# A change to a kernel

A Trainium2 kernel in raw Bass. Each change is traced through the code before it is run; then its result is given, and at the end why.

## The inputs

From the reference program:

~~~python
D_MODEL = 1024
BATCH = 1
SEQ = 512
DEPTH = 1
GRID_W = 64
CTX_LEN = 256
ATTN_HEADS = 4
ATTN_QK_DIM = 64
ATTN_V_DIM = 2 * ATTN_QK_DIM
ATTN_WIDTH = ATTN_HEADS * ATTN_V_DIM
QKV_WIDTH = 3 * ATTN_WIDTH
AXIS_DIM = ATTN_QK_DIM // 2
ROPE_THETA = 10000.0
Q_BLOCK = 128
POOL_WIDTH = D_MODEL - ATTN_WIDTH
POOL_WINDOWS = (2, 4, 8, 16)
N_POOL_GROUPS = len(POOL_WINDOWS)
POOL_GROUP = POOL_WIDTH // N_POOL_GROUPS
IN_WIDTH = QKV_WIDTH + POOL_WIDTH
N_EXPERTS = 64
TOP_K = 8
N_GROUPS = 8
TOPK_GROUPS = 4
EXPERT_DIM = 256
SHARED_DIM = 256
ROUTED_SCALE = 2.5
EXPERT_BLOCK = 256
EPS = 1e-6
kernel_name = "hybrid_diffattn_pool_moe_dit_layer"
_drawn_inputs = setup_inputs
def setup_inputs(seed: int = 0) -> dict:
    key = jax.random.key(seed)
    ks = jax.random.split(key, 32)
    f32 = jnp.float32
    L, D, E, F, FS = DEPTH, D_MODEL, N_EXPERTS, EXPERT_DIM, SHARED_DIM
    def nrm(k, shape, scale=1.0):
        return jax.random.normal(k, shape, f32) * scale
    def gain(k, shape, s=0.05):
        return 1.0 + s * jax.random.normal(k, shape, f32)
    return {
        "x": nrm(ks[0], (BATCH, SEQ, D)),
        "c": nrm(ks[1], (BATCH, D)),
        "ctx": nrm(ks[2], (BATCH, CTX_LEN, D)),
        "c_ctx": nrm(ks[3], (D,)),
        "w_ada": nrm(ks[4], (L, D, 6 * D), D ** -0.5),
        "b_ada": nrm(ks[5], (L, 6 * D), 0.01),
        "g_pre_mix": gain(ks[6], (L, D)),
        "g_post_mix": gain(ks[7], (L, D)),
        "g_pre_ffn": gain(ks[8], (L, D)),
        "g_post_ffn": gain(ks[9], (L, D)),
        "w_in": nrm(ks[10], (L, D, IN_WIDTH), D ** -0.5),
        "lambda_q1": nrm(ks[11], (L, ATTN_QK_DIM), 0.1),
        "lambda_k1": nrm(ks[12], (L, ATTN_QK_DIM), 0.1),
        "lambda_q2": nrm(ks[13], (L, ATTN_QK_DIM), 0.1),
        "lambda_k2": nrm(ks[14], (L, ATTN_QK_DIM), 0.1),
        "g_subln": gain(ks[15], (L, ATTN_V_DIM)),
        "w_pool": nrm(ks[16], (L, N_POOL_GROUPS, POOL_GROUP, POOL_GROUP), POOL_GROUP ** -0.5),
        "b_pool": nrm(ks[17], (L, POOL_WIDTH), 0.01),
        "pool_scale": gain(ks[18], (L, POOL_WIDTH), 0.1),
        "w_out": nrm(ks[19], (L, D, D), D ** -0.5),
        "w_router": nrm(ks[20], (L, D, E), D ** -0.5),
        "router_bias": nrm(ks[21], (L, E), 0.01),
        "w_e_gate": nrm(ks[22], (L, E, D, F), D ** -0.5),
        "w_e_up": nrm(ks[23], (L, E, D, F), D ** -0.5),
        "w_e_down": nrm(ks[24], (L, E, F, D), F ** -0.5),
        "w_sh_gate": nrm(ks[25], (L, D, FS), D ** -0.5),
        "w_sh_up": nrm(ks[26], (L, D, FS), D ** -0.5),
        "w_sh_down": nrm(ks[27], (L, FS, D), FS ** -0.5),
    }
def setup_inputs(seed=0):
    import zlib
    import numpy as np
    out = dict(_drawn_inputs(seed))
    spreads = {}
    factors = {}
    for name, (base, spread) in spreads.items():
        noise = np.random.default_rng([zlib.crc32(name.encode()), seed]).standard_normal(out[name].shape)
        drawn = base * np.exp(spread * noise) if base else spread * noise
        out[name] = __import__('jax').numpy.asarray(drawn.astype(out[name].dtype))
    for name, factor in factors.items():
        out[name] = (out[name] * factor).astype(out[name].dtype)
    return out
~~~

## The kernel

This version passes the check below. Parts that the changes do not touch are left out, as marked.

~~~python
from contextlib import ExitStack
import concourse.bass as bass
import numpy as np
from concourse import mybir
F32 = mybir.dt.float32
F32R = mybir.dt.float32r
I32 = mybir.dt.int32
U32 = mybir.dt.uint32
ALU = mybir.AluOpType
ACT = mybir.ActivationFunctionType
AX = mybir.AxisListType.X
P = 128
D = 1024
KD = D // P
T = 512
NT = T // P
CTX = 256
NC_ = CTX // P
KEYS = CTX + T
NKEY = KEYS // P
HEADS = 4
E = 64
TOPK = 8
F = 256
FJ = F // P
GRID_W = 64
EPS = 1e-6
LAM_INIT = 0.2
SCALE = 64 ** -0.5
ROUTED_SCALE = 2.5
WINDOWS = (2, 4, 8, 16)
FAR = 8192.0
NE = E + 1
SUB = 64
MAXB = 128
PAIRS = MAXB // 2
FIRST_KS = 3
CW = KD * F
EW = 3 * CW
IOTA = 128
MAGIC = 12582912.0
PAD = 8
TP = T + 2 * PAD
NB = 6
ADDED = 2
C_ID = 0
C_EPS = C_ID + P
FIRST = C_EPS + 1
C_TRI = FIRST
C_ONE = C_TRI + P
C_IOTA = C_ONE + P
C_JLT = C_IOTA + IOTA
C_TOK = C_JLT + 64
C_U = C_TOK + NT
C_HALF = C_U + 1
C_LO = C_HALF + 1
C_FAC = C_LO + P
C_QUART = C_FAC + 64
NCONST = C_QUART + 1
# ... lines 60 to 89 left out
def build(nc, a, hbuf, sums, out):
    with ExitStack() as ctx:
        def sb(name, shape, dt=F32):
            return ctx.enter_context(nc.sbuf_tensor(name, shape, dt))
        def sem(name):
            return ctx.enter_context(nc.semaphore(name))
# ... lines 96 to 110 left out
        with ExitStack() as first:
            def sb1(name, shape, dt=F32):
                return first.enter_context(nc.sbuf_tensor(name, shape, dt))
# ... lines 114 to 118 left out
        with ExitStack() as second:
            def sb2(name, shape, dt=F32):
                return second.enter_context(nc.sbuf_tensor(name, shape, dt))
# ... lines 122 to 124 left out
        with ExitStack() as third:
            def sb3(name, shape, dt=F32):
                return third.enter_context(nc.sbuf_tensor(name, shape, dt))
            acc = sb3("acc", [P, 2, NT, D])
            fscr = sb3("fscr", [P, D])
        psum = ctx.enter_context(nc.psum_tensor("psum", [P, 4096], F32))
        pp = [psum[:, 1024 * i:1024 * i + 1024] for i in range(4)]
# ... lines 132 to 201 left out
        sg = rows[:, 2048:2304]
# ... lines 203 to 252 left out
        s_w = sem("gate_up_arrived")
# ... lines 254 to 299 left out
        s_sh_st = [sem(f"shared_rows_stored{i}") for i in range(NT)]
# ... lines 301 to 312 left out
        s_cdn = sem("down_copied")
        s_gt = [sem(f"gathered{i}") for i in range(2)]
        s_x1b = sem("mixed_rows_loaded")
        s_xte = sem("block_transposed")
        s_raw = sem("slot_tokens_kept")
        s_sel2 = sem("slot_tokens_by_quarter")
        s_gu = sem("gate_up")
        s_sil = sem("block_silu")
        s_hm = sem("hidden")
        s_ht = sem("hidden_transposed")
        s_hte = sem("hidden_evacuated")
        s_dn = sem("down")
        s_yev = sem("down_evacuated")
# ... lines 326 to 339 left out
        NSMALL = 8
        HALF_ROWS = (4, 6, 7, 9, 11, 12, 14, 16)
        UNITS = NT * HEADS
        OUT_POOL = [(j, n) for j in range(HEADS, KD) for n in range(2)]
        def kp(w, n):
            return w.rearrange("(p k) n -> p k n", k=n)
        @block.sync
        def _(sp):
# ... lines 348 to 375 left out
            def load_gate_up(n):
                srcs = ((a["w_e_gate"][0, n - 1], a["w_e_up"][0, n - 1]) if n else (a["w_sh_gate"][0], a["w_sh_up"][0]))
                for u, src in enumerate(srcs):
                    o = (n % NB) * EW + u * CW
                    sp.dma_start(wring[:, o:o + CW], src.rearrange("(p k) f -> p (k f)", k=KD)).then_inc(s_wg[n % NB], 16)
            def load_down(n):
                src = a["w_e_down"][0, n - 1] if n else a["w_sh_down"][0]
                o = (n % NB) * EW + 2 * CW
                sp.dma_start(wring[:, o:o + CW], src.rearrange("(p j) n -> p (j n)", j=FJ)).then_inc(s_wd[n % NB], 16)
            def load(n):
                load_gate_up(n)
                load_down(n)
            def gate_up_arrived(n):
                sp.wait_ge(s_wg[n % NB], 32 * (n // NB + 1))
                sp.sem_inc(s_w, 1)
            def down_arrived(n):
                sp.wait_ge(s_wd[n % NB], 16 * (n // NB + 1))
                sp.sem_inc(s_wdn, 1)
            def arrived(n):
                gate_up_arrived(n)
                down_arrived(n)
            def last_gate_up_of(n):
                return sp.value_load(ltab[0:1, n - 1:n], min_val=NT + 1, max_val=PAIRS + NT)
            def last_down_of(n):
                return last_gate_up_of(n) + 1
# ... lines 401 to 430 left out
            for n in range(NB, NE):
# ... lines 432 to 434 left out
                if n == NB:
                    sp.wait_ge(s_gu, NT)
                else:
                    if n == NB + 1:
                        sp.wait_ge(s_tab, 1)
                    sp.wait_ge(s_gu, last_gate_up_of(n - NB))
                load_gate_up(n)
                if n == NB + 1:
                    sp.wait_ge(s_dn, NT)
                if n > NB + 1:
                    sp.wait_ge(s_dn, last_down_of(n - 1 - NB))
                if n > NB:
                    load_down(n - 1)
            gate_up_arrived(NE - 2)
            down_arrived(NE - 3)
            sp.wait_ge(s_dn, last_down_of(NE - 1 - NB))
            load_down(NE - 1)
            down_arrived(NE - 2)
            arrived(NE - 1)
            sp.wait_ge(s_dn, last_down_of(NE - NB))
            for t in range(ADDED, NT):
                sp.wait_ge(s_mixed[t], 16)
# ... lines 457 to 466 left out
        def _(pool):
# ... lines 468 to 487 left out
            def gather(p, q, set_by):
                pool.wait_ge(s_gi, set_by)
                pool.sem_inc(s_pgo, 1)
                for s in range(4):
                    pool.indirect_dma_start(xg[q][:, 256 * s:256 * s + 256], None, hrows,
                                            bass.IndirectOffsetOnAxis(gidx[:, q, s:s + 1].bitcast(U32), 0),
                                            bounds_check=4 * T - 1, oob_is_err=False).then_inc(s_gt[q], 16)
            def scatter(p, q, rows_of_pair, indices_set):
                pool.wait_ge(s_si, indices_set)
                pool.sem_inc(s_pgo, 1)
                pool.indirect_dma_start(sums, bass.IndirectOffsetOnAxis(sidx[:, q:q + 1].bitcast(U32), 0),
                                        rows_of_pair, None, bounds_check=2 * T - 1, oob_is_err=False,
                                        compute_op=ALU.add).then_inc(s_scat, 16)
            def score_of_selected(t):
                pool.wait_ge(s_e8, t + 1)
                pool.tensor_tensor(weq[:, t], weq[:, t], sct[:, t:t + 1, :].to_broadcast([P, TOPK, E]), ALU.mult)\
                    .then_inc(s_wq, 1)
# ... lines 505 to 510 left out
            gather(0, 0, 1)
            pool.wait_ge(s_sh_st[0], 16)
            gather(1, 1, 1)
            pool.wait_ge(s_sum0, 16)
            pool.wait_ge(s_adre, 8)
            scatter(-3, 0, arow[:, 3], 1)
            for t in range(NT):
                pool.wait_ge(s_sh_st[t], 16)
            nb = pool.value_load(ntab[0:1, 0:1], min_val=E, max_val=MAXB - 1)
            pairs = pool.snap((nb + 1) // 2)
# ... lines 521 to 546 left out
        def _(act):
            order = [0]
            def then(ins):
                order[0] += 1
                ins.then_inc(s_ca, 1)
                act.wait_ge(s_ca, order[0])
# ... lines 553 to 557 left out
            act.wait_ge(s_c, 32)
            act.activation(sc2.rearrange("p k s -> p s k"), c2, ACT.Silu).then_inc(s_silc, 1)
            for t in range(NC_ + NT):
                if t == 0:
# ... lines 562 to 568 left out
            def keep_turned(t):
                act.wait_ge(s_tp, t + 1)
                dst = hcT[:, :, t * P:(t + 1) * P] if t < NC_ else hxT[:, :, (t - NC_) * P:(t - NC_ + 1) * P]
                act.copy(dst, pp[t % 2][:, :].rearrange("p (k t) -> p k t", k=KD)).then_inc(s_tev, 1)
# ... lines 573 to 594 left out
            def exponentials(u, s):
                if s == 0:
                    if u >= 3:
                        act.wait_ge(s_aTp, u - 2)
                    act.wait_ge(s_nmx, u + 1)
                c0 = 2 * KEYS * (u % 2) + KEYS * s
                act.activation(e12[u % 3][:, s, :], psum[:, c0:c0 + KEYS], ACT.Exp, bias=nmx[:, u % 2, s:s + 1],
                               scale=SCALE, accum_out=lsum[:, u, s:s + 1]).then_inc(s_exp, 1)
            def keep_probabilities(u):
                act.wait_ge(s_aTp, u + 1)
                if u >= 2:
                    act.wait_ge(s_o, u - 1)
                act.copy(aT[:, u % 2].rearrange("p (b c) q -> p b (c q)", b=2),
                         pp[3].rearrange("p (b n) -> p b n", b=2)[:, :, 0:KEYS // 2]).then_inc(s_aTe, 1)
            def keep_head_rows(u):
                t, h = divmod(u, HEADS)
                act.wait_ge(s_o, u + 1)
                act.activation(oall[:, t, h, :], pp[3][:, KEYS // 2:512], ACT.Copy, scale=rl[:, u, 0:1])\
                   .then_inc(s_oe, 1)
            def head_squares(u):
                t, h = divmod(u, HEADS)
                act.wait_ge(s_oe, u + 1)
                act.activation(junk[:, (u % 2) * P:(u % 2) * P + P], oall[:, t, h, :], ACT.Square,
                               accum_out=ossq[:, u:u + 1]).then_inc(s_osq, 1)
                if u:
                    act.wait_ge(s_osq, u)
# ... lines 621 to 632 left out
            def keep_heads_turned(t):
                act.wait_ge(s_oT, t + 1)
                if t >= 2:
                    act.wait_ge(s_y, t - 1)
                act.activation(headT[:, t % 2], pp[2][:, 512 * (t % 2):512 * (t % 2) + 512]
                               .rearrange("p (h q) -> p h q", h=HEADS), ACT.Copy, scale=gsub8).then_inc(s_cat, 1)
            def y_rms(t):
                act.wait_ge(s_y, t + 1)
                then(act.activation(junk, pp[t % 2], ACT.Square, accum_out=yssq[:, t:t + 1]))
                act.activation(yrst[:, t:t + 1], yssq[:, t:t + 1], ACT.Sqrt, scale=1.0 / D,
                               bias=cst[:, C_EPS:C_EPS + 1]).then_inc(s_yrs, 1)
            def h_rms(t):
                act.wait_ge(s_x1, t + 1)
                then(act.activation(junk, xres[:, t, :], ACT.Square, accum_out=hssq[:, t:t + 1]))
                act.activation(hrst[:, t:t + 1], hssq[:, t:t + 1], ACT.Sqrt, scale=1.0 / D,
                               bias=cst[:, C_EPS:C_EPS + 1]).then_inc(s_hrs, 1)
            def keep_h_turned(t):
                act.wait_ge(s_htp, t + 1)
                act.copy(hTt[t], pp[3].rearrange("p (k t) -> p k t", k=KD)).then_inc(s_hte0, 1)
            def logit_exponentials(t):
                act.wait_ge(s_lg, t + 1)
                act.activation(rt[:, 0, t * E:(t + 1) * E], pp[3][:, 0:E], ACT.Exp, scale=-1.0).then_inc(s_lge, 1)
            def table_of(func):
                then(act.activation(vec[:, 188:189], cst[:, C_EPS:C_EPS + 1], func))
            def shared_silu(n):
                act.wait_ge(s_gu, n + 1)
                if n:
                    act.wait_ge(s_hm, n)
                act.activation(sg_sh, pp[2][:, 512 * (n % 2):512 * (n % 2) + F], ACT.Silu).then_inc(s_sil, 1)
            def shared_keep(n):
                act.wait_ge(s_ht, n + 1)
                if n >= 2:
                    act.wait_ge(s_dn, n - 1)
                act.copy(hT_sh[:, n % 2], pp[1][:, 512:512 + F].rearrange("p (j q) -> p j q", j=FJ)).then_inc(s_hte, 1)
            def shared_rows(n):
                act.wait_ge(s_dn, n + 1)
                if n == 1:
                    act.wait_ge(s_mixed[2], 16)
                if n == 2:
                    act.wait_ge(s_tm, NT)
                act.copy(ysh[n], pp[3 if n == 2 else 0]).then_inc(s_yev, 1)
                act.wait_ge(s_yev, n + 1)
                act.dma_start(sums[n * P:(n + 1) * P, :], ysh[n]).then_inc(s_sh_st[n], 16)
            def place_distances(c):
                act.wait_ge(s_slo, 1)
                if c == 2:
                    act.wait_ge(s_mixed[3], 16)
                for k in range(TOPK):
                    last = act.activation(pick[c][:, k, :], cst[:, C_LO:C_LO + P], ACT.Abs,
                                          bias=nslo[:, c * TOPK + k:c * TOPK + k + 1], scale=1.0)
                then(last)
            def pick_places(c):
                act.activation(pick[c], pick[c], ACT.Relu, bias=cst[:, C_ONE:C_ONE + 1], scale=-1.0).then_inc(s_pick, 1)
            def down_weights(p):
                e = act.value_load(tab[0:1, bass.ds(p * 2 + 3, 1)], min_val=0, max_val=E - 1)
                return e, act.snap(((e + 1) % NB) * EW + 2 * CW)
            def copy_down(e, w0):
                act.wait_ge(s_wdn, e + 2)
                for j in range(FJ):
                    act.copy(cur_d[:, j, :], wring[:, bass.ds(w0 + j * D, D)]).then_inc(s_cdn, 1)
            def gather_index(p, q):
                act.wait_ge(s_xte, p - 1)
                act.copy(gidx[:, q, :], slot_g[:, bass.ds((p + 1) * 4, 4)]).then_inc(s_gi, 1)
            def scatter_index(p, q):
                act.copy(sidx[:, q:q + 1], slot_idx[:, bass.ds(p + 1, 1)]).then_inc(s_si, 1)
            keep_heads_turned(0)
# ... lines 699 to 714 left out
            table_of(ACT.Sqrt)
            keep_h_turned(2)
            y_rms(3)
            h_rms(3)
            table_of(ACT.Exp)
            logit_exponentials(2)
            table_of(ACT.Silu)
            act.wait_ge(s_h, NT)
            shared_silu(0)
            keep_h_turned(3)
            table_of(ACT.Exp)
            logit_exponentials(3)
            table_of(ACT.Silu)
            shared_silu(1)
            shared_keep(0)
            shared_silu(2)
            shared_keep(1)
            place_distances(2)
            shared_rows(0)
            pick_places(2)
            place_distances(3)
            pick_places(3)
            shared_keep(2)
            shared_silu(3)
            shared_rows(1)
            shared_keep(3)
            shared_rows(2)
            shared_rows(3)
            act.wait_ge(s_idx, 1)
            act.wait_ge(s_tab, 1)
            act.sem_inc(s_cdn, FJ)
            nb = act.value_load(ntab[0:1, 0:1], min_val=E, max_val=MAXB - 1)
            pairs = act.snap((nb + 1) // 2)
            for n in range(1, NT):
                act.wait_ge(s_sh_st[n], 16)
            def keep_y(n, q, scattered):
                act.wait_ge(s_dn, n)
                act.wait_ge(s_scat, scattered)
                act.copy(ysb[:, q], pp[q]).then_inc(s_yev, 1)
            with act.Fori(0, pairs, 2) as i:
                for q in range(2):
                    gather_index(i + (q + 2), q)
                    e, w0 = down_weights(i + q)
                    act.wait_ge(s_gu, i + (q + NT + 1))
                    act.activation(sg, pp[2][:, 512 * q:512 * q + F], ACT.Silu).then_inc(s_sil, 1)
                    keep_y(i + (q + NT + 1), 1 - q, i * 16 + (16 * q + 16))
                    scatter_index(i + (q - 1), 1 - q)
                    copy_down(e, w0)
            turns = act.snap((pairs + 1) // 2)
            n_down = act.snap(turns * 2 + (NT + 1))
            n_scattered = act.snap(turns * 32 + 16)
            keep_y(n_down, 1, n_scattered)
            scatter_index(turns * 2 - 1, 1)
            table_of(ACT.Sqrt)
            act.wait_ge(s_routed, 1)
            for t in range(NT):
                act.dma_start(acc[:, 1, t, :], sums[T + t * P:T + (t + 1) * P, :]).then_inc(s_yin[t][1], 16)
            for t in range(NT):
                act.wait_ge(s_comb, t + 1)
                then(act.activation(fscr[:], acc[:, 0, t, :], ACT.Square, accum_out=fssq[:, t:t + 1]))
                act.activation(frst[:, t:t + 1], fssq[:, t:t + 1], ACT.Sqrt, scale=1.0 / D,
                               bias=cst[:, C_EPS:C_EPS + 1]).then_inc(s_frs, 1)
        @block.tensor
        def _(pe):
            pe.wait_ge(s_cst, 16)
            pe.wait_ge(s_silc, 1)
            def ada_rows(kk):
                pe.wait_ge(s_wa[kk], 16)
                if kk == 0:
                    pe.wait_ge(s_ad0, 1)
                cols = wa[kk // 2][:, kk % 2, :].rearrange("p (r q h k) -> p r h k q", r=2, h=2, k=4)
                for n in range(4):
                    last = pe.matmul(pp[2][32 * n:32 * n + 2, 0:512].rearrange("s (k q) -> s k q", k=4), sc2[:, kk, :],
                                     cols[:, n // 2, n % 2], start=(kk == 0), stop=(kk == KD - 1))
                return last
            def turn(t):
                pe.wait_ge(s_xn, t + 1)
                if t >= 2:
                    pe.wait_ge(s_tev, t - 1)
                for k in range(KD):
                    turned = pe.transpose(pp[t % 2][:, k * P:(k + 1) * P], xn[:, t % 4, k, :], ident)
                turned.then_inc(s_tp, 1)
# ... lines 797 to 806 left out
            for n in range(22):
# ... lines 808 to 812 left out
                for k in range(KD):
# ... lines 814 to 819 left out
                    elif n < 16:
                        c0 = (n - 4) * P if n < 12 else 1536 + (n - 12) * P
                        o, l, r = bank, w_in[:, k, c0:c0 + P], hxT[:, k, :]
                    else:
                        i = n - 16
                        l = hcT[:, k, i * P:(i + 1) * P] if i < NC_ else hxT[:, k, (i - NC_) * P:(i - NC_ + 1) * P]
                        o, r = bank, w_in[:, k, 1024:1536]
                    last = pe.matmul(o, l, r, start=(k == 0), stop=(k == KD - 1))
                last.then_inc(s_ip, 1)
            def pool_products():
                pe.wait_ge(s_wpool, 16)
                for g in range(4):
                    pe.wait_ge(s_pd, g + 1)
                    pe.matmul(pp[2 + g // 2][:, 512 * (g % 2):512 * (g % 2) + 512], wpool[:, g, :], pT[:, g, :],
                              start=True, stop=True).then_inc(s_pm, 1)
            def modulation_rows():
                pe.wait_ge(s_small, 16 * NSMALL)
                pe.wait_ge(s_poolout, 4)
                for cc in range(8):
                    if cc % 4 == 0:
                        pe.wait_ge(s_part[cc // 4], KD)
                    if cc >= 2:
                        pe.wait_ge(s_adre, cc - 1)
                    pe.matmul(pp[3][:, 512 * (cc % 2):512 * (cc % 2) + 512], ones, part[:, 512 * cc:512 * cc + 512],
                              start=True, stop=True).then_inc(s_adr, 1)
# ... lines 845 to 862 left out
            def turn_probabilities(u):
                pe.wait_ge(s_a, u + 1)
                if u:
                    pe.wait_ge(s_aTe, u)
                else:
                    pe.wait_ge(s_adre, 8)
                for c in (3, 4, 5, 0, 1, 2):
                    if c == 0 and u:
                        pe.wait_ge(s_oe, u)
                    o0 = c // 3 * 512 + c % 3 * P
                    last = pe.transpose(pp[3][:, o0:o0 + P], e12[u % 3][:, 0, c * P:(c + 1) * P], ident)
                last.then_inc(s_aTp, 1)
            def attend(u):
                pe.wait_ge(s_aTe, u + 1)
                for c in range(NKEY):
                    last = pe.matmul(pp[3][:, KEYS // 2:512], aT[:, u % 2, c, :],
                                     vv[:, c, u % HEADS * P:(u % HEADS + 1) * P], start=(c == 0), stop=(c == NKEY - 1))
                last.then_inc(s_o, 1)
            def out_pool(t, terms):
                if t >= 2:
                    pe.wait_ge(s_yk, t - 1)
                for j, n in terms:
                    pe.matmul(pp[t % 2][:, 512 * n:512 * n + 512], poolT[:, j - HEADS, t * P:(t + 1) * P],
                              w_out[:, j, 512 * n:512 * n + 512], start=(j == HEADS), stop=False)
            def turn_heads(t):
                if t == 0:
                    pe.wait_ge(s_ors, 1)
                pe.wait_ge(s_on, t + 1)
                if t >= 2:
                    pe.wait_ge(s_cat, t - 1)
                for h in range(HEADS):
                    o0 = 512 * (t % 2) + h * P
                    last = pe.transpose(pp[2][:, o0:o0 + P], oall[:, t, h, :], ident)
                last.then_inc(s_oT, 1)
            def out_heads(t, js):
                pe.wait_ge(s_cat, t + 1)
                for j in js:
                    for n in range(2):
                        last = pe.matmul(pp[t % 2][:, 512 * n:512 * n + 512], headT[:, t % 2, j, :],
                                         w_out[:, j, 512 * n:512 * n + 512], start=False, stop=(j == HEADS - 1))
                if js[-1] == HEADS - 1:
                    last.then_inc(s_y, 1)
            def turn_h(t):
                pe.wait_ge(s_h, t + 1)
                if t:
                    pe.wait_ge(s_lge, t)
                else:
                    pe.wait_ge(s_oe, UNITS)
                for k in range(KD):
                    last = pe.transpose(pp[3][:, k * P:(k + 1) * P],
                                        y1[:, t % 2, k:D:KD], ident)
                last.then_inc(s_htp, 1)
            def logits(t):
                if t == 0:
                    pe.wait_ge(s_wr, 16)
                pe.wait_ge(s_hte0, t + 1)
                for k in range(KD):
                    last = pe.matmul(pp[3][:, 0:E], hTt[t][:, k, :], w_r[:, k, :], start=(k == 0), stop=(k == KD - 1))
                last.then_inc(s_lg, 1)
# ... lines 922 to 925 left out
            for k in range(1, UNITS + 2):
# ... lines 927 to 930 left out
                elif k == UNITS - 1:
                    pe.wait_ge(s_exp, 2 * (UNITS - 1))
                    pe.wait_ge(s_wout, 16)
                    out_pool(0, OUT_POOL[0:2])
                else:
                    out_pool(0, OUT_POOL[2 + 3 * (k - UNITS):5 + 3 * (k - UNITS)])
                if k >= 2:
# ... lines 938 to 958 left out
            def ranks():
                pe.wait_ge(s_sel, NT)
                o = pp[3][:, 0:(NT + 1) * E].rearrange("p (c e) -> p c e", c=NT + 1)
                before = cst[:, C_TRI:C_TRI + P]
                def later(c):
                    return selt[:, c:c + 1, :].to_broadcast([P, NT - c, E])
                pe.matmul(o[:, 0, :], before, selt[:, 0, :], start=True, stop=True)
                pe.matmul(o[:, 1:, :], ones, later(0), start=True, stop=False)
                pe.matmul(o[:, 1:NT, :], before, selt[:, 1:, :], start=False, stop=False)
                for c in range(1, NT):
                    last = pe.matmul(o[:, c + 1:, :], ones, later(c), start=False, stop=(c == NT - 1))
                last.then_inc(s_rk, 1)
            def table_rows():
                pe.wait_ge(s_bt, 1)
                pe.matmul(pp[1][0:1, 0:P], btab[:, 0:1], ident, start=True, stop=True).then_inc(s_btr, 1)
            def slot_table(c):
                pe.wait_ge(s_ab, c + 1)
                if c >= 2:
                    pe.wait_ge(s_pick, c - 1)
                for k in range(TOPK):
                    last = pe.matmul(pp[3][:, 0:2 * PAIRS], pick[c][:, k, :],
                                     place2[c % 2][:, k].rearrange("p v b -> p (v b)"),
                                     start=(c == 0 and k == 0), stop=(c == NT - 1 and k == TOPK - 1))
                last.then_inc(s_tm, 1)
            def quarters():
                pe.wait_ge(s_raw, 1)
                for s in range(4):
                    for c in range(4):
                        last = pe.matmul(pp[2][32 * c:32 * c + 32, PAIRS * s:PAIRS * s + PAIRS],
                                         cst[:, C_ID + 32 * s:C_ID + 32 * s + 32], vraw[:, 0:PAIRS],
                                         start=True, stop=True)
                last.then_inc(s_sel2, 1)
            def shared_gate_up(n, ks):
                if n == 0:
                    pe.wait_ge(s_w, 1)
                pe.wait_ge(s_hte0, n + 1)
                if n >= 2:
                    pe.wait_ge(s_hm, n - 1)
                o = pp[2][:, 512 * (n % 2):512 * (n % 2) + 512].rearrange("p (s f) -> p s f", s=2)
                w = wring[:, 0:2 * CW].rearrange("p (s k f) -> p s k f", s=2, k=KD)
                for k in ks:
                    last = pe.matmul(o, hTt[n][:, k, :], w[:, :, k, :], start=(k == 0), stop=(k == KD - 1))
                if ks[-1] == KD - 1:
                    last.then_inc(s_gu, 1)
            def shared_hidden(n):
                pe.wait_ge(s_hm, n + 1)
                if n:
                    pe.wait_ge(s_hte, n)
                for j in range(FJ):
                    last = pe.transpose(pp[1][:, 512 + j * P:512 + (j + 1) * P], hmid_sh[:, j:F:FJ], ident)
                last.then_inc(s_ht, 1)
            def shared_down(n):
                pe.wait_ge(s_hte, n + 1)
                if n == 2:
                    pe.wait_ge(s_raw, 1)
                elif n:
                    pe.wait_ge(s_yev, min(n, 2))
                o = pp[3 if n == 2 else 0]
                pe.wait_ge(s_wdn, 1)
                w = wring[:, 2 * CW:3 * CW].rearrange("p (j n) -> p j n", j=FJ)
                for m in range(2):
                    for j in range(FJ):
                        last = pe.matmul(o[:, 512 * m:512 * m + 512], hT_sh[:, n % 2, j, :],
                                         w[:, j, 512 * m:512 * m + 512], start=(j == 0), stop=(j == FJ - 1))
                last.then_inc(s_dn, 1)
            def weights_of(p):
                e = pe.value_load(tab[0:1, bass.ds(p * 2 + 2, 1)], min_val=0, max_val=E - 1)
                return e, pe.snap(((e + 1) % NB) * EW)
            def gate_up(p, q, w0):
                w = wring[:, bass.ds(w0, 2 * CW)].rearrange("p (u k f) -> p u k f", u=2, k=KD)
                pe.wait_ge(s_cgu, p * 2 + 1)
                for k in range(KD):
                    if k == FIRST_KS:
                        pe.wait_ge(s_cgu, p * 2 + 2)
                    for g in range(2):
                        last = pe.matmul(pp[2][SUB * g:SUB * g + SUB, 512 * q:512 * q + 2 * F]
                                         .rearrange("p (u f) -> p u f", u=2),
                                         xT[:, q, k, SUB * g:SUB * g + SUB], cur_g[:, :, k, :] if g else w[:, :, k, :],
                                         start=(k == 0), stop=(k == KD - 1))
                last.then_inc(s_gu, 1)
            def down(copied, q, e, w0):
                pe.wait_ge(s_wdn, e + 2)
                for j in range(FJ):
                    pe.wait_ge(s_cdn, copied + j)
                    for m in range(2):
                        for g in range(2):
                            last = pe.matmul(pp[q][SUB * g:SUB * g + SUB, 512 * m:512 * m + 512],
                                             hTb[:, j, SUB * g:SUB * g + SUB],
                                             cur_d[:, j, 512 * m:512 * m + 512] if g else
                                             wring[:, bass.ds(w0 + (2 * CW + j * D + 512 * m), 512)],
                                             start=(j == 0), stop=(j == FJ - 1))
                last.then_inc(s_dn, 1)
            def turn_hidden(q):
                for j in range(FJ):
                    last = pe.transpose(pp[3][:, 512 * q + j * P:512 * q + (j + 1) * P], hmid[:, j:F:FJ], ident)
                last.then_inc(s_ht, 1)
            shared_gate_up(0, range(KD))
            shared_gate_up(1, range(0, 2))
            turn_h(3)
            shared_gate_up(1, range(2, 4))
            logits(3)
            shared_gate_up(1, range(4, KD))
            shared_hidden(0)
            shared_gate_up(2, range(0, 3))
            ranks()
            shared_gate_up(2, range(3, KD))
            shared_hidden(1)
            shared_down(0)
            shared_gate_up(3, range(0, 3))
            slot_table(0)
            shared_gate_up(3, range(3, 4))
            shared_hidden(2)
            slot_table(1)
            slot_table(2)
            table_rows()
            slot_table(3)
            shared_gate_up(3, range(4, 5))
            quarters()
            shared_gate_up(3, range(5, KD))
            shared_down(1)
            shared_down(2)
            shared_hidden(3)
            shared_down(3)
            pe.wait_ge(s_tab, 1)
            nb = pe.value_load(ntab[0:1, 0:1], min_val=E, max_val=MAXB - 1)
            pairs = pe.snap((nb + 1) // 2)
            pe.wait_ge(s_yev, NT - 1)
            with pe.Fori(0, pairs, 2) as i:
                for q in range(2):
                    before = (e, w0) if q else weights_of(i - 1)
                    e, w0 = weights_of(i + q)
                    pe.wait_ge(s_hm, i + (q + NT))
                    turn_hidden(1 - q)
                    pe.wait_ge(s_xte, i + (q + 1))
                    pe.wait_ge(s_w, e + 2)
                    gate_up(i + q, q, w0)
                    pe.wait_ge(s_hte, i + (q + NT))
                    pe.wait_ge(s_yev, i + (q + NT - 1))
                    down(i * 2 + (2 * q + 1), 1 - q, *before)
            turns = pe.snap((pairs + 1) // 2)
            n_down = pe.snap(turns * 2 + NT)
            pe.wait_ge(s_hm, n_down)
            turn_hidden(1)
            pe.wait_ge(s_hte, n_down)
            n_kept = pe.snap(turns * 2 + (NT - 1))
            pe.wait_ge(s_yev, n_kept)
            down(turns * 4 + 1, 1, *weights_of(turns * 2 - 1))
        @block.vector
        def _(dve):
            order = [0]
            def then(ins):
                order[0] += 1
                ins.then_inc(s_cd, 1)
                dve.wait_ge(s_cd, order[0])
            dve.memset(pp[2][:, 0:512], 0.0).then_inc(s_ad0, 1)
            dve.wait_ge(s_sq, 1)
            then(dve.reciprocal(rstd, rstd))
            for t in range(NC_ + NT):
                src = ctx_in[:, t, :] if t < NC_ else xres[:, t - NC_, :]
                if t >= 4:
                    dve.wait_ge(s_tp, t - 3)
# ... lines 1120 to 1142 left out
            def add_half_row(k):
                if k == 0:
                    dve.wait_ge(s_brow, 16)
                else:
                    dve.wait_ge(s_part[0], k)
                dve.wait_ge(s_wrow[0], 16 * (k + 1))
                dve.scalar_tensor_tensor(part[:, 0:2048], wrow[0], sc2[:, k, 0:1], part[:, 0:2048],
                                         ALU.mult, ALU.add).then_inc(s_part[0], 1)
            for n in range(4, 12):
                h = (n - 4) % HEADS
                dst = qT[:, h, :] if n < 8 else kT[:, h, CTX:]
                r = raw[:, n % 2, :]
                dve.wait_ge(s_ipe, n + 1)
# ... lines 1156 to 1158 left out
                then(dve.tensor_tensor(dst, dst, swp, ALU.add))
                dve.sem_inc(s_rope, 1)
                if n > 4:
                    add_half_row(n - 5)
            dve.wait_ge(s_small, 16 * NSMALL)
            for i in range(2):
                then(dve.tensor_tensor_reduce(lamv[:, 2 * i, :], lamv[:, 2 * i, :], lamv[:, 2 * i + 1, :], 1.0, 0.0,
                                              ALU.mult, ALU.add, dots[:, i:i + 1]))
            dve.sem_inc(s_dots, 1)
            for g, w in enumerate(WINDOWS):
                p = pT[:, g, :]
# ... lines 1170 to 1184 left out
                then(dve.scalar_tensor_tensor(p, cur, 1.0 / w, p, ALU.mult, ALU.subtract))
                dve.sem_inc(s_pd, 1)
                if g == 0:
                    add_half_row(KD - 1)
# ... lines 1189 to 1192 left out
            def keep_modulation_row(cc):
# ... lines 1194 to 1201 left out
                elif r == 2:
                    last = dve.scalar_tensor_tensor(dst, src, 1.0, grow[:, 1, c0:c0 + 512], ALU.add, ALU.mult)
                else:
                    last = dve.tensor_tensor(dst, src, grow[:, 0 if r == 0 else 2, c0:c0 + 512], ALU.mult)
                last.then_inc(s_adre, 1)
# ... lines 1207 to 1235 left out
                def spread(v):
                    return v.rearrange("p (g a) -> p g a", a=1).to_broadcast([P, 8, 8])
# ... lines 1238 to 1250 left out
            def score_maxima(u):
                c0 = 2 * KEYS * (u % 2)
                dve.wait_ge(s_sc, u + 1)
                if u >= 2:
                    dve.wait_ge(s_nmx, u - 1)
                then(dve.tensor_reduce(mx[:, u % 2], psum[:, c0:c0 + 2 * KEYS].rearrange("p (s n) -> p s n", s=2), AX, ALU.max))
                dve.tensor_scalar(nmx[:, u % 2], mx[:, u % 2], -SCALE, None, ALU.mult).then_inc(s_nmx, 1)
            def difference(u):
                e = e12[u % 3]
                dve.wait_ge(s_exp, 2 * u + 2)
                then(dve.reciprocal(rl[:, u], lsum[:, u]))
                then(dve.tensor_scalar(ratio[:, u:u + 1], lsum[:, u, 0:1], rl[:, u, 1:2], lam, ALU.mult, ALU.mult))
                dve.scalar_tensor_tensor(e[:, 0, :], e[:, 1, :], ratio[:, u:u + 1], e[:, 0, :],
                                         ALU.mult, ALU.add).then_inc(s_a, 1)
            def normalise_heads(t):
                dve.tensor_tensor(oall[:, t], oall[:, t],
                                  orst[:, t * HEADS:(t + 1) * HEADS].rearrange("p (h a) -> p h a", a=1)
                                  .to_broadcast([P, HEADS, P]), ALU.mult).then_inc(s_on, 1)
            def mix_into_x(t):
                y = y1[:, t % 2, :]
                dve.wait_ge(s_yrs, t + 1)
                if t >= 2:
                    dve.wait_ge(s_hst[t % 2], 16 * (t // 2))
                    dve.wait_ge(s_htp, t - 1)
                then(dve.reciprocal(yrst[:, t:t + 1], yrst[:, t:t + 1]))
                then(dve.scalar_tensor_tensor(y, pp[t % 2], yrst[:, t:t + 1], arow[:, 0], ALU.mult, ALU.mult))
                dve.sem_inc(s_yk, 1)
                dve.tensor_tensor(xres[:, t, :], xres[:, t, :], y, ALU.add).then_inc(s_x1, 1)
            def expert_input(t):
                dve.wait_ge(s_hrs, t + 1)
                then(dve.reciprocal(hrst[:, t:t + 1], hrst[:, t:t + 1]))
                h = y1[:, t % 2, :]
                then(dve.scalar_tensor_tensor(h, xres[:, t, :], hrst[:, t:t + 1], arow[:, 2], ALU.mult, ALU.mult))
                dve.tensor_tensor(h, h, arow[:, 1], ALU.add).then_inc(s_h, 1)
# ... lines 1285 to 1304 left out
            def shared_mid(n):
                dve.wait_ge(s_sil, n + 1)
                if n:
                    dve.wait_ge(s_ht, n)
                dve.tensor_tensor(hmid_sh, sg_sh, pp[2][:, 512 * (n % 2) + F:512 * (n % 2) + 2 * F], ALU.mult)\
                   .then_inc(s_hm, 1)
            mix_into_x(0)
            expert_input(0)
# ... lines 1313 to 1324 left out
            def weights_of_selected(t0, t1):
                dve.wait_ge(s_wq, t1)
                dve.tensor_reduce(wk[:, t0 * TOPK:t1 * TOPK], weq[:, t0:t1].rearrange("p c k e -> p (c k) e"), AX,
                                  ALU.add).then_inc(s_wkr, 1)
# ... lines 1329 to 1355 left out
            def block_table():
                then(dve.tensor_scalar(own[0:1, :], cum[0:1, :], 0.5, 0.25, ALU.mult, ALU.add))
                then(dve.tensor_scalar(own[0:1, :], own[0:1, :], MAGIC, None, ALU.add))
                then(dve.tensor_scalar(ltab[0:1, :], own[0:1, :], MAGIC, float(NT), ALU.subtract, ALU.add))
                then(dve.tensor_copy(ntab[0:1, 0:1], cum[0:1, E - 1:E]))
                dve.wait_ge(s_btr, 1)
                dve.tensor_scalar(tab[0:1, 0:2], ones[0:1, 0:2], 0.0, None, ALU.mult)
                then(dve.tensor_scalar(tab[0:1, P + 2:P + 16], ones[0:1, 0:14], float(E - 1), None, ALU.mult))
                then(dve.tensor_copy(tab[0:1, 2:P + 2], pp[1][0:1, 0:P]))
                dve.sem_inc(s_tab, 1)
            def onehots(c):
                if c >= 2:
                    dve.wait_ge(s_tm, c - 1)
                def col(v, n):
                    return v[:, c * TOPK:(c + 1) * TOPK].rearrange("p (k a) -> p k a", a=1).to_broadcast([P, TOPK, n])
                def row(c0, n):
                    return cst[:, c0:c0 + n].rearrange("p (a n) -> p a n", a=1).to_broadcast([P, TOPK, n])
                b = place2[c % 2]
                if c < 2:
# ... lines 1375 to 1388 left out
            then(dve.tensor_copy(vraw, pp[3][:, 0:2 * PAIRS]))
            dve.sem_inc(s_raw, 1)
            dve.tensor_scalar(slot_idx[:, 1:1 + PAIRS], vraw[:, 0:PAIRS], cst[:, C_HALF:C_HALF + 1], None, ALU.add)
            dve.tensor_copy(slot_w[:, 0:PAIRS], vraw[:, PAIRS:])
# ... lines 1393 to 1398 left out
            then(dve.tensor_scalar(slot_g[:, 4:n].rearrange("p (b s) -> p b s", s=4), tok, 4.0,
                                   cst[:, C_QUART:C_QUART + 1], ALU.mult, ALU.add))
            dve.sem_inc(s_idx, 1)
            block_table()
            def gate_up_weights(p):
                e = dve.value_load(tab[0:1, bass.ds(p * 2 + 3, 1)], min_val=0, max_val=E - 1)
                return e, dve.snap(((e + 1) % NB) * EW)
            def copy_gate_up(e, w0):
                dve.wait_ge(s_w, e + 2)
                w = wring[:, bass.ds(w0, 2 * CW)].rearrange("p (u k f) -> p u k f", u=2, k=KD)
                for k0, k1 in ((0, FIRST_KS), (FIRST_KS, KD)):
                    dve.tensor_copy(cur_g[:, :, k0:k1, :], w[:, :, k0:k1, :]).then_inc(s_cgu, 1)
            def turn_block(q, gathered):
                dve.wait_ge(s_gt[q], gathered)
                dve.transpose(xT[:, q].rearrange("p k (s r) -> p s k r", s=4),
                              xg[q].rearrange("p (s r k) -> p s k r", s=4, k=KD)).then_inc(s_xte, 1)
            shared_mid(3)
            dve.wait_ge(s_gu, NT)
            copy_gate_up(*gate_up_weights(0))
            turn_block(0, 64)
            nb = dve.value_load(ntab[0:1, 0:1], min_val=E, max_val=MAXB - 1)
            pairs = dve.snap((nb + 1) // 2)
            with dve.Fori(0, pairs, 2) as i:
                for q in range(2):
                    e, w0 = gate_up_weights(i + (q + 1))
                    turn_block(1 - q, i * 32 + 64 * (q + 1))
                    dve.wait_ge(s_sil, i + (q + NT + 1))
                    dve.scalar_tensor_tensor(hmid, sg, slot_w[:, bass.ds(i + q, 1)],
                                             pp[2][:, 512 * q + F:512 * q + 2 * F], ALU.mult, ALU.mult)\
                       .then_inc(s_hm, 1)
                    dve.wait_ge(s_gu, i + (q + NT + 1))
                    copy_gate_up(e, w0)
                    dve.wait_ge(s_ht, i + (q + NT + 2))
                    dve.wait_ge(s_dn, i + (q + NT + 1))
                    dve.tensor_copy(hTb, pp[3][:, 512 * q:512 * q + F].rearrange("p (j q) -> p j q", j=FJ))\
                       .then_inc(s_hte, 1)
            def add_sums(t):
                for i in range(2):
                    dve.wait_ge(s_yin[t][i], 16)
                dve.tensor_tensor(acc[:, 0, t, :], acc[:, 0, t, :], acc[:, 1, t, :], ALU.add).then_inc(s_comb, 1)
            def finish(t):
                y = acc[:, 0, t, :]
                dve.wait_ge(s_frs, t + 1)
                then(dve.reciprocal(frst[:, t:t + 1], frst[:, t:t + 1]))
                last = dve.scalar_tensor_tensor(y, y, frst[:, t:t + 1], arow[:, 3], ALU.mult, ALU.mult)
                if t >= ADDED:
                    then(last)
                    dve.wait_ge(s_x1b, 16 * (NT - ADDED))
                    last = dve.tensor_tensor(y, y, x1b[:, t, :], ALU.add)
                last.then_inc(s_fin, 1)
# ... lines 1449 to 1453 left out
_INS = ["x", "c", "ctx", "c_ctx", "w_ada", "b_ada", "g_pre_mix", "g_post_mix", "g_pre_ffn", "g_post_ffn", "w_in",
        "lambda_q1", "lambda_k1", "lambda_q2", "lambda_k2", "g_subln", "w_pool", "b_pool", "pool_scale", "w_out",
        "w_router", "router_bias", "w_e_gate", "w_e_up", "w_e_down", "w_sh_gate", "w_sh_up", "w_sh_down"]
def kernel(**inputs):
    import concourse.bacc as bacc
    from concourse.bass_utils import run_bass_kernel_spmd as run
    nc = bacc.Bacc("TRN2", target_bir_lowering=False, num_devices=1)
    arrays, aps = {}, {}
    for name in _INS:
        arr = np.ascontiguousarray(inputs[name])
        arrays[f"in_{name}"] = arr
        aps[name] = nc.dram_tensor(f"in_{name}", arr.shape, mybir.dt.from_np(arr.dtype), kind="ExternalInput").ap()
    arrays["in_consts"], arrays["in_rope"] = constants()
    aps["rope"] = nc.dram_tensor("in_rope", (P, 2 * T), F32, kind="ExternalInput").ap()
    aps["consts"] = nc.dram_tensor("in_consts", (P, NCONST), F32, kind="ExternalInput").ap()
    out = nc.dram_tensor("out_y", (1, T, D), F32, kind="ExternalOutput").ap()
    hbuf = nc.dram_tensor("h_rows", (T, D), F32, kind="Internal").ap()
    sums = nc.dram_tensor("expert_sums", (2 * T, D), F32, kind="Internal").ap()
    build(nc, aps, hbuf, sums, out)
    r = run(nc, [arrays], core_ids=[0])
    return r.results[0]["out_y"]
~~~

## The check

Each version is built for the chip and then run in the instruction-level simulator with its race detector on. The run must end, and the outputs must be finite and agree with the reference within bounds. A version can fail by a data race, a semaphore race, a deadlock, NaN or inf, wrong values, a read of memory that it has not written, or a refusal by the build. The simulator fills memory that was never written with NaN and refuses most reads of bytes that still belong to an earlier tile.

## Change 1, to the kernel above

~~~diff
--- before.py
+++ after.py
@@ -730,36 +730,47 @@
             shared_silu(2)
             shared_keep(1)
             place_distances(2)
-            shared_rows(0)
             pick_places(2)
             place_distances(3)
             pick_places(3)
+            shared_silu(3)
+            shared_rows(0)
             shared_keep(2)
-            shared_silu(3)
             shared_rows(1)
-            shared_keep(3)
-            shared_rows(2)
-            shared_rows(3)
             act.wait_ge(s_idx, 1)
             act.wait_ge(s_tab, 1)
-            act.sem_inc(s_cdn, FJ)
             nb = act.value_load(ntab[0:1, 0:1], min_val=E, max_val=MAXB - 1)
             pairs = act.snap((nb + 1) // 2)
-            for n in range(1, NT):
-                act.wait_ge(s_sh_st[n], 16)
             def keep_y(n, q, scattered):
                 act.wait_ge(s_dn, n)
                 act.wait_ge(s_scat, scattered)
                 act.copy(ysb[:, q], pp[q]).then_inc(s_yev, 1)
-            with act.Fori(0, pairs, 2) as i:
+            def open_pass(p, q):
+                gather_index(p + 2, q)
+                w = down_weights(p)
+                act.wait_ge(s_gu, p + (NT + 1))
+                act.activation(sg, pp[2][:, 512 * q:512 * q + F], ACT.Silu).then_inc(s_sil, 1)
+                return w
+            def close_pass(p, q, w):
+                keep_y(p + (NT + 1), 1 - q, p * 16 + 16)
+                scatter_index(p - 1, 1 - q)
+                copy_down(*w)
+            w = open_pass(0, 0)
+            shared_keep(3)
+            shared_rows(2)
+            shared_rows(3)
+            act.sem_inc(s_cdn, FJ)
+            for n in range(1, NT):
+                act.wait_ge(s_sh_st[n], 16)
+            act.sem_inc(s_yev, 1)
+            scatter_index(-1, 1)
+            copy_down(*w)
+            w = open_pass(1, 1)
+            close_pass(1, 1, w)
+            with act.Fori(2, pairs, 2) as i:
                 for q in range(2):
-                    gather_index(i + (q + 2), q)
-                    e, w0 = down_weights(i + q)
-                    act.wait_ge(s_gu, i + (q + NT + 1))
-                    act.activation(sg, pp[2][:, 512 * q:512 * q + F], ACT.Silu).then_inc(s_sil, 1)
-                    keep_y(i + (q + NT + 1), 1 - q, i * 16 + (16 * q + 16))
-                    scatter_index(i + (q - 1), 1 - q)
-                    copy_down(e, w0)
+                    w = open_pass(i + q, q)
+                    close_pass(i + q, q, w)
             turns = act.snap((pairs + 1) // 2)
             n_down = act.snap(turns * 2 + (NT + 1))
             n_scattered = act.snap(turns * 32 + 16)
@@ -1006,7 +1017,7 @@
                     pe.wait_ge(s_hte, n)
                 for j in range(FJ):
                     last = pe.transpose(pp[1][:, 512 + j * P:512 + (j + 1) * P], hmid_sh[:, j:F:FJ], ident)
-                last.then_inc(s_ht, 1)
+                last.then_inc(s_ht, 2 if n == NT - 1 else 1)
             def shared_down(n):
                 pe.wait_ge(s_hte, n + 1)
                 if n == 2:
@@ -1020,7 +1031,7 @@
                     for j in range(FJ):
                         last = pe.matmul(o[:, 512 * m:512 * m + 512], hT_sh[:, n % 2, j, :],
                                          w[:, j, 512 * m:512 * m + 512], start=(j == 0), stop=(j == FJ - 1))
-                last.then_inc(s_dn, 1)
+                last.then_inc(s_dn, 2 if n == NT - 1 else 1)
             def weights_of(p):
                 e = pe.value_load(tab[0:1, bass.ds(p * 2 + 2, 1)], min_val=0, max_val=E - 1)
                 return e, pe.snap(((e + 1) % NB) * EW)
@@ -1063,38 +1074,45 @@
             ranks()
             shared_gate_up(2, range(3, KD))
             shared_hidden(1)
-            shared_down(0)
-            shared_gate_up(3, range(0, 3))
+            shared_gate_up(3, range(KD))
             slot_table(0)
-            shared_gate_up(3, range(3, 4))
-            shared_hidden(2)
             slot_table(1)
             slot_table(2)
             table_rows()
             slot_table(3)
-            shared_gate_up(3, range(4, 5))
+            shared_down(0)
             quarters()
-            shared_gate_up(3, range(5, KD))
+            shared_hidden(2)
             shared_down(1)
-            shared_down(2)
-            shared_hidden(3)
-            shared_down(3)
             pe.wait_ge(s_tab, 1)
             nb = pe.value_load(ntab[0:1, 0:1], min_val=E, max_val=MAXB - 1)
             pairs = pe.snap((nb + 1) // 2)
+            def open_pass(p, q, w):
+                pe.wait_ge(s_xte, p + 1)
+                pe.wait_ge(s_w, w[0] + 2)
+                gate_up(p, q, w[1])
+            def full_pass(p, q, before, w):
+                pe.wait_ge(s_hm, p + NT)
+                turn_hidden(1 - q)
+                open_pass(p, q, w)
+                pe.wait_ge(s_hte, p + NT)
+                pe.wait_ge(s_yev, p + (NT - 1))
+                down(p * 2 + 1, 1 - q, *before)
+            w0 = weights_of(0)
+            pe.wait_ge(s_hm, NT)
+            open_pass(0, 0, w0)
+            shared_hidden(3)
+            shared_down(2)
+            shared_down(3)
+            w1 = weights_of(1)
             pe.wait_ge(s_yev, NT - 1)
-            with pe.Fori(0, pairs, 2) as i:
-                for q in range(2):
-                    before = (e, w0) if q else weights_of(i - 1)
-                    e, w0 = weights_of(i + q)
-                    pe.wait_ge(s_hm, i + (q + NT))
-                    turn_hidden(1 - q)
-                    pe.wait_ge(s_xte, i + (q + 1))
-                    pe.wait_ge(s_w, e + 2)
-                    gate_up(i + q, q, w0)
-                    pe.wait_ge(s_hte, i + (q + NT))
-                    pe.wait_ge(s_yev, i + (q + NT - 1))
-                    down(i * 2 + (2 * q + 1), 1 - q, *before)
+            full_pass(1, 1, w0, w1)
+            with pe.Fori(2, pairs, 2) as i:
+                before = weights_of(i - 1)
+                w = weights_of(i)
+                full_pass(i, 0, before, w)
+                w1 = weights_of(i + 1)
+                full_pass(i + 1, 1, w, w1)
             turns = pe.snap((pairs + 1) // 2)
             n_down = pe.snap(turns * 2 + NT)
             pe.wait_ge(s_hm, n_down)
@@ -1423,6 +1441,7 @@
                     e, w0 = gate_up_weights(i + (q + 1))
                     turn_block(1 - q, i * 32 + 64 * (q + 1))
                     dve.wait_ge(s_sil, i + (q + NT + 1))
+                    dve.wait_ge(s_ht, i + (q + NT))
                     dve.scalar_tensor_tensor(hmid, sg, slot_w[:, bass.ds(i + q, 1)],
                                              pp[2][:, 512 * q + F:512 * q + 2 * F], ALU.mult, ALU.mult)\
                        .then_inc(s_hm, 1)
~~~

### Trace

1. Hunks, in order.
- ACT prologue: `shared_rows(0)` moves behind `pick_places(3)`, and `shared_silu(3)` moves ahead of `shared_keep(2)`. `shared_keep(3)`, `shared_rows(2)`, `shared_rows(3)`, the `s_cdn` bump and the `s_sh_st` waits move behind a peeled `open_pass(0, 0)`.
- ACT pass 0: `keep_y` becomes `act.sem_inc(s_yev, 1)`. Pass 1 is peeled and the loop starts at 2.
- PE `shared_hidden`, `shared_down`: n = 3 adds 2 to `s_ht` and `s_dn`.
- PE schedule: `shared_gate_up(3)` runs whole, `shared_down(0)` and `shared_hidden(2)` move behind the slot tables, and pass 0's gate/up precedes `shared_hidden(3)`, `shared_down(2)` and `shared_down(3)`. The dummy turn and down of pass 0 are gone.
- DVE: a new `s_ht` wait before the `hmid` write.

2. Counts. `s_ht` goes 1, 2, 3, 5. `turn_hidden(0)` in `full_pass(1)` makes 6, and DVE's pass 0 waits `i + (q + NT + 2)` = 6. `s_dn` goes 1, 2, 3, 5, and the first real down makes 6. ACT's pass 1 `keep_y` waits 1 + 5 = 6. `s_yev` is 4 after `shared_rows(3)`, 5 after the bump and 6 after pass 1. All agree with the old numbering. A middle pass, p = 10, has down waiting for `s_cdn` 21 and 22. Supply is 2 + 2·10 = 22 after pass 9. With 33 pairs the old loop ran passes 0..33; the new one peels 0 and 1 and runs 2..33. With 32 it ends at 31. `turns` still matches.

3. Is an increment of 2 on a matmul legal? The Trainium skill's overview says compute semaphores step by 1 and DMA ones by 16. The printed code uses 2 only in `sem_inc(s_cdn, FJ)`, a sequencer operation. The overview line reads as a convention against DMA's 16. No page describes a refusal of a larger immediate in `then_inc`, so this remains a residual risk.

4. Does the jump 3→5 let a waiter through early? Waits for 4 (`shared_keep(3)`, `shared_rows(3)`, SP's `s_dn` NT, DVE's new `s_ht` wait in pass 0) and for 5 are all met only by the n = 3 instruction. DVE's `s_dn` 5 before writing `hTb` therefore means that `shared_down(3)` is finished. No early passage.

5. PSUM `pp[2]` first half. `quarters()` writes columns 0:256 and now precedes `shared_hidden(2)`, whose wait `s_hm` ≥ 3 used to order it behind `shared_mid(2)`. Can it hit that read? `quarters` waits `s_raw`, a DVE bump after the `vraw` copy. DVE's position of `shared_mid(2)` is left out, but the old PE placed `shared_hidden(2)` before `slot_table(1)`, and the visible `onehots(3)` waits `s_tm` ≥ 2. Had `shared_mid(2)` stood behind that wait, the passing code would deadlock. It therefore precedes `vraw`. The PSUM page calls the VectorE queue strict FIFO; the intervening DVE operations and the waited `then` complete before `s_raw`. ACT's silu read is covered too, since `shared_mid(2)` waits `s_sil` 3.

6. Pass 0 gate/up on the same half. PE waits `s_hm` ≥ 4, from `shared_mid(3)`, which follows the DVE reads of the quarters. Pass 1 writes the other half after `s_hm` ≥ 5. Bank order holds.

7. `pp[0]`, `pp[1]`, `pp[3]`. `shared_down(1)` waits `s_yev` 1 and `shared_down(3)` waits 2, so `pp[0]` has been emptied. `shared_down(2)` uses `pp[3]` after `s_raw`. `full_pass(1)` follows `pe.wait_ge(s_yev, NT - 1)`, so `turn_hidden(0)` cannot overtake the copy in `shared_rows(2)`. Its down to `pp[0]` waits `s_yev` 4, hence `shared_rows(3)`. Pass 2's down to `pp[1]` waits 5; `shared_keep(3)` has read `pp[1]` by then, because `shared_down(3)` waits `s_hte` 4.

8. Deadlock walk. ACT: `shared_silu(3)` needs `s_gu` 4 and `s_hm` 3, reached without `shared_rows(0)`. `shared_rows(0)` needs `shared_down(0)`, behind `slot_table(3)`, which needs `s_pick` 2, already issued. `shared_keep(2)` needs `shared_hidden(2)`, and `shared_rows(1)` needs `shared_down(1)`; both precede PE's `s_tab` wait. `open_pass(0)` needs `s_xte` 1 and `s_gu` 5. DVE reaches `turn_block(0)` after `shared_mid(3)` with `s_sil` 4 and `s_ht` 3. Gather 0 has no wait on later shared rows, and gather 1 needs only `s_sh_st[0]`. PE then runs `shared_hidden(3)` with `s_hte` 3, ACT keeps it, and both downs follow. DVE's new wait for 4 is met by the 5. The chain closes.

9. Buffers shared with `hmid_sh`, `sg_sh` and `ysh`. Their aliases are left out. If `hmid` shares with `hmid_sh`, the new `dve.wait_ge(s_ht, i + (q + NT))` covers it; in pass 1 the earlier wait for 6 does. `sg` in pass 0 is written after `s_gu` 5, which follows `s_hm` 4, so `shared_mid(3)` has read `sg_sh`. Only `sg` and `gidx` are written ahead of the moved `s_sh_st` waits. `cur_d`, and `ysb` in pass 1, are still behind them. An overlap of `sg` with `ysh` cannot be read from the printed lines.

10. Removed `keep_y` of pass 0. It wrote `ysb[:, 1]` before `scatter_index(-1, 1)`. The Pool loop is left out, and its scatter for that index may read `ysb[:, 1]`. Is a stale or unwritten row harmful? The scatter carries `bounds_check=2 * T - 1, oob_is_err=False`, and that slot formerly carried the meaningless down of a dummy pass while the results were right. Its index column must therefore keep those rows out of the used sums. Whether the bytes were ever written depends on unseen aliases, a second residual risk. The removed `s_scat` wait guarded `sidx[:, 1]`; the visible earlier scatter uses `sidx[:, 0]`. Pass 1's 32 covers both scatters.

11. Semaphore order for `act.sem_inc(s_yev, 1)`: `shared_rows(3)` itself waits `s_yev` 4 before its DMA, so the bump cannot precede an engine increment. For `s_hte`, DVE's fifth increment follows `s_ht` 6, which PE issues only after `shared_down(3)` waited 4. `cur_d` in pass 1 is rewritten after `s_dn` 6. These orders are closed.

12. Weights: SP refills slot 0's down part only after `s_dn` ≥ NT, now all four shared downs, and its gate/up part after `s_gu` 4. Pass 0's weights were prefetched; the arrival lines are partly left out, but SP's printed waits there need no late shared work.

13. Forecast: no certain fault emerges. The riskiest access is the early `quarters` write into `pp[2]`, closed by `pe.wait_ge(s_raw, 1)` and DVE order. Residual doubt sits with the step of 2 on a matmul and the unwritten `ysb[:, 1]`. A pass is expected.

Verdict before the run: it passes the check (chance of passing: 70 in 100).

### Result

The version passed the check. It also gave the right result on a Trainium2 chip.

## Why change 1 passed

A near version deadlocked:

~~~text
DeadlockException: Deadlock detected!
simulate(): machine quiescent with 42 timeline(s) still parked — deadlock:
  core 0 I-185: parked on SemWait { wait: SyncWait { sync_type: semaphore, id: 204, ant_name: Some("block_table"), wait_mode: sem_ge_imm, wait_value: Some(1), wait_reg: None }, receive_overhead_ns: 0 }
  core 0 I-1954: parked on SemWait { wait: SyncWait { sync_type: semaphore, id: 208, ant_name: Some("slot_table_products"), wait_mode: sem_ge_imm, wait_value: Some(4), wait_reg: None }, receive_overhead_ns: 8 }
[cut]
~~~

From that version to this one:

~~~diff
--- before.py
+++ after.py
@@ -731,10 +731,10 @@
             shared_keep(1)
             place_distances(2)
-            shared_rows(0)
             pick_places(2)
             place_distances(3)
             pick_places(3)
+            shared_silu(3)
+            shared_rows(0)
             shared_keep(2)
-            shared_silu(3)
             shared_rows(1)
             act.wait_ge(s_idx, 1)
@@ -763,5 +763,7 @@
             for n in range(1, NT):
                 act.wait_ge(s_sh_st[n], 16)
-            close_pass(0, 0, w)
+            act.sem_inc(s_yev, 1)
+            scatter_index(-1, 1)
+            copy_down(*w)
             w = open_pass(1, 1)
             close_pass(1, 1, w)
@@ -1016,5 +1018,5 @@
                 for j in range(FJ):
                     last = pe.transpose(pp[1][:, 512 + j * P:512 + (j + 1) * P], hmid_sh[:, j:F:FJ], ident)
-                last.then_inc(s_ht, 1)
+                last.then_inc(s_ht, 2 if n == NT - 1 else 1)
             def shared_down(n):
                 pe.wait_ge(s_hte, n + 1)
@@ -1030,5 +1032,5 @@
                         last = pe.matmul(o[:, 512 * m:512 * m + 512], hT_sh[:, n % 2, j, :],
                                          w[:, j, 512 * m:512 * m + 512], start=(j == 0), stop=(j == FJ - 1))
-                last.then_inc(s_dn, 1)
+                last.then_inc(s_dn, 2 if n == NT - 1 else 1)
             def weights_of(p):
                 e = pe.value_load(tab[0:1, bass.ds(p * 2 + 2, 1)], min_val=0, max_val=E - 1)
@@ -1103,6 +1105,4 @@
             shared_down(2)
             shared_down(3)
-            pe.sem_inc(s_ht, 1)
-            pe.sem_inc(s_dn, 1)
             w1 = weights_of(1)
             pe.wait_ge(s_yev, NT - 1)
~~~

The riskiest change moves `shared_down(0)` behind `slot_table(3)` on PE. On ACT, `shared_rows(0)` waits `act.wait_ge(s_dn, n + 1)`, which is `s_dn` 1, from that product. PE's `slot_table(2)` and `slot_table(3)` wait `s_pick` 1 and 2, posted by `pick_places(2)` and `pick_places(3)`. The final ACT order issues both picks, then `shared_silu(3)`, and only then `shared_rows(0)`, so every producer is reachable.

The near version kept `shared_rows(0)` ahead of both picks. ACT then waits for `s_dn` 1 while PE, with the same order in both versions, waits in `slot_table(2)` for `s_pick` 1: a closed ring. Only `slot_table(0)` and `slot_table(1)` can post, so `s_tm` stops at 2. The wait on "slot_table_products" for 4 is likely the `s_tm` wait before the `vraw` copy, and the "block_table" wait likely lies downstream. Both would be victims. The message is cut and names no engine.

The rule, that an in-order stream cannot pass its own unmet wait, follows from the code and fits the message. The original kernel was protected by PE running `shared_down(0)` before `slot_table(0)`. The edits to `s_ht`, `s_dn` and pass 0's `keep_y` lie past the stuck point, so the near run does not test them.

The trace in hindsight. The forecast was right. Step 8 decided it, with the picks ahead of `shared_rows(0)`.

Step 8's "gather 1 needs only `s_sh_st[0]`" is incomplete: `gather(1, 1, 1)` also waits `s_gi` 1, though `gather(0, 0, 1)`, ahead of it on Pool, has already waited for that value.

Step 9's "Only `sg` and `gidx` are written ahead of the moved `s_sh_st` waits" is false: DVE's `hmid` write waits `s_sil` 5, which ACT now posts before those waits, so `hmid` is ahead too. Pass 0's `hTb` write can also come ahead: it waits `s_ht` 6 and `s_dn` 5, and PE reaches `turn_hidden(0)` after `s_yev` 3 and `s_hm` 5, none of which needs those waits.

Steps 9, 10 and 12 leaned on left-out aliases, Pool lines or arrival lines. The result settles that the build accepts the step of 2 from step 3, and that the `ysb[:, 1]` and `sg` doubts did no harm in the runs made.

To carry over. When a product is moved later on one engine, check that no consumer waiting for it on another in-order engine stands ahead of increments which the first engine needs before reaching that product.
